# A change to a kernel

A Trainium2 kernel in Tile for eight cores. Each change is traced through the code before it is run; then its result is given, and at the end why.

## The inputs

From the reference program:

~~~python
D_MODEL = 1024
BATCH = 1
SEQ = 256
DEPTH = 2
N_MIXERS = 2
N_POOL_GROUPS = 4
POOL_GROUP = D_MODEL // N_POOL_GROUPS
POOL_WINDOWS = (2, 4, 8, 16)
N_HEADS = 16
QK_NOPE = 64
QK_ROPE = 32
V_HEAD = 64
Q_LORA = D_MODEL // 4
KV_LORA = D_MODEL // 8
ROPE_THETA = 10000.0
D_FF = 11 * D_MODEL // 4
Q_BLOCK = 128
EPS = 1e-6
N_MOD = 9
N_POOL_LAYERS = (DEPTH + 1) // 2
N_MLA_LAYERS = DEPTH // 2
ATTN_SCALE = (QK_NOPE + QK_ROPE) ** -0.5
kernel_name = "hybrid_pool_mla_macaron_encoder"
_drawn_inputs = setup_float32
def setup_float32(seed: int = 0) -> dict:
    key = jax.random.key(0)
    ks = jax.random.split(key, 20)
    n = jax.random.normal
    f32 = jnp.float32
    return {
        "x": n(ks[0], (BATCH, SEQ, D_MODEL), f32),
        "c": n(ks[1], (BATCH, D_MODEL), f32),
        "ada_w": n(ks[2], (DEPTH, D_MODEL, N_MOD * D_MODEL), f32) * (0.5 * D_MODEL ** -0.5),
        "ada_b": n(ks[3], (DEPTH, N_MOD * D_MODEL), f32) * 0.01,
        "norm_g": 1.0 + 0.05 * n(ks[4], (DEPTH, 6, D_MODEL), f32),
        "ffn_w_in": n(ks[5], (DEPTH, 2, D_MODEL, 2 * D_FF), f32) * D_MODEL ** -0.5,
        "ffn_w_out": n(ks[6], (DEPTH, 2, D_FF, D_MODEL), f32) * D_FF ** -0.5,
        "pool_w": n(ks[7], (N_POOL_LAYERS, N_POOL_GROUPS, POOL_GROUP, POOL_GROUP), f32) * POOL_GROUP ** -0.5,
        "pool_b": n(ks[8], (N_POOL_LAYERS, N_POOL_GROUPS, POOL_GROUP), f32) * 0.01,
        "pool_scale": 1.0 + 0.05 * n(ks[9], (N_POOL_LAYERS, D_MODEL), f32),
        "mla_w_in": n(ks[10], (N_MLA_LAYERS, D_MODEL, Q_LORA + KV_LORA + QK_ROPE), f32) * D_MODEL ** -0.5,
        "mla_q_norm": 1.0 + 0.05 * n(ks[11], (N_MLA_LAYERS, Q_LORA), f32),
        "mla_kv_norm": 1.0 + 0.05 * n(ks[12], (N_MLA_LAYERS, KV_LORA), f32),
        "mla_w_uq": n(ks[13], (N_MLA_LAYERS, Q_LORA, N_HEADS, QK_NOPE + QK_ROPE), f32) * Q_LORA ** -0.5,
        "mla_w_uk": n(ks[14], (N_MLA_LAYERS, KV_LORA, N_HEADS, QK_NOPE), f32) * KV_LORA ** -0.5,
        "mla_w_uv": n(ks[15], (N_MLA_LAYERS, KV_LORA, N_HEADS, V_HEAD), f32) * KV_LORA ** -0.5,
        "mla_w_o": n(ks[16], (N_MLA_LAYERS, N_HEADS * V_HEAD, D_MODEL), f32) * (N_HEADS * V_HEAD) ** -0.5,
    }
def setup_float32(seed=0):
    import zlib
    import numpy as np
    out = dict(_drawn_inputs(seed))
    spreads = {}
    factors = {'pool_b': 4.215, 'mla_q_norm': 5.6}
    for name, (base, spread) in spreads.items():
        noise = np.random.default_rng([zlib.crc32(name.encode()), seed]).standard_normal(out[name].shape)
        drawn = base * np.exp(spread * noise) if base else spread * noise
        out[name] = __import__('jax').numpy.asarray(drawn.astype(out[name].dtype))
    for name, factor in factors.items():
        out[name] = (out[name] * factor).astype(out[name].dtype)
    return out
def setup_inputs():
    return {k: jnp.asarray(v).astype(jnp.bfloat16) for k, v in setup_float32(0).items()}
~~~

## The kernel

This version passes the check below. Parts that the changes do not touch are left out, as marked.

~~~python
import math
import numpy as np
from concourse import mybir
import concourse.bass as bass
from concourse.masks import make_identity
ALU = mybir.AluOpType
AF = mybir.ActivationFunctionType
BF = mybir.dt.bfloat16
F32 = mybir.dt.float32
P = 128
NS = 2
TT = 256 // NS
T = TT // 8
HALO = 8
WIN = T + 2 * HALO
NCH = TT + 2 * HALO
NT = NS * T
DFF = 352
FT = ((0, 128), (128, 128), (256, 96))
POOL_WINDOWS = (2, 4, 8, 16)
SCALE = float((64 + 32) ** -0.5)
EPS = 1e-6
SET_LE = "natural_log_exp_and_others"
def input_shard_spec():
    return {"ffn_w_out": (None, None, ("core_a", "core_b", "hbm"), None)}
def _tables():
# ... lines 27 to 31 left out
    for r in range(8):
# ... lines 33 to 35 left out
        tab[r, :, 0:NT] = np.tile(np.concatenate([c, c], 0), (4, 1))
        tab[r, :, NT:2 * NT] = np.tile(np.concatenate([-sn, sn], 0), (4, 1))
# ... lines 38 to 50 left out
def bc(ap, dim, n):
    a = ap.unsqueeze(dim)
    shape = list(a.shape)
    shape[dim] = n
    return a.broadcast_to(shape)
PE, ACT, DVE = "PE", "ACT", "DVE"
GAP = {PE: 200, ACT: 150, DVE: 130}
class Thread:
    def __init__(self, gen, ready):
        self.gen, self.ready, self.want, self.done = gen, ready, None, False
class Driver:
    def __init__(self, warm=None):
        self.free = {PE: 0.0, ACT: 0.0, DVE: 0.0}
        self.warm = warm
        self.dma = 0.0
        self.live = 0
    def run(self, gens):
        threads = [Thread(g, 0.0) for g in gens]
        joins = {}
        def advance(i, th):
            while True:
# ... lines 72 to 79 left out
                elif isinstance(w, tuple) and w[0] == "SEND":
                    self.dma = max(th.ready + 410, self.dma) + w[1]
                    th.ready = self.dma + 380
                elif isinstance(w, tuple) and w[0] == "LOAD":
                    self.dma = max(th.ready + 900, self.dma) + w[1]
                elif isinstance(w, tuple):
                    th.want = w
                    return
                elif isinstance(w, Thread):
                    th.want = w
                    return
# ... lines 91 to 97 left out
        while True:
            for th in list(threads):
                while not th.done and isinstance(th.want, Thread) and th.want.done:
                    th.ready = max(th.ready, th.want.ready)
                    advance(0, th)
            live = [th for th in threads if not th.done and not isinstance(th.want, Thread)]
            if not live:
                break
            live = [th for th in live if len(th.want) < 5 or self.live + th.want[4] <= 5] or live
# ... lines 107 to 110 left out
            start = max(th.ready, self.free[e])
            if e == PE and self.warm:
                idle = start - self.free[e]
                self.warm(int(max(0.0, idle - 100) * 0.65 / 131))
            self.free[e] = start + ns
            th.ready = start + (ns + GAP[e] if len(th.want) == 2 or th.want[2] else 0)
            advance(0, th)
def kernel(tc, ins, outs):
# ... lines 119 to 122 left out
    NTAB = tab_np.shape[1]
    tab_d = nc.inline_tensor(tab_np)
    with (
        tc.sbuf_pool(name="cst", bufs=1) as cst,
        tc.sbuf_pool(name="wk", bufs=1) as wk,
        tc.psum_pool(name="pg", bufs=5) as pg,
        tc.psum_pool(name="pt", bufs=2) as pt,
        tc.psum_pool(name="pw", bufs=1) as pwm,
    ):
        py = pg
        mod_r = [cst.tile([P, 8, 3], F32, name=f"modr{i}") for i in range(6)]
        NPC = 2
        CPP = 8 // NPC
        rv, hall = {}, {}
        for f in range(4):
            w = WIN if f == 0 else T
            for s in range(NS):
                for q in range(NPC):
                    rv[f, s, q] = cst.tile([P, 8, CPP, w], BF, name=f"rv{f}{s}{q}")
                if f > 0:
                    hall[f, s] = cst.tile([P, 8, 8, T], BF, name=f"hall{f}{s}")
        h0 = cst.tile([P, 8, 256 + 2 * HALO], BF, name="h0", tag="h0")
        h0v = [h0[:, :, HALO + s * TT:HALO + (s + 1) * TT] for s in range(NS)]
        ckr = cst.tile([P, 2, 8, NT], BF, name="ckr")
        oall = [[nc.dram_tensor(f"oall{i}", [8, T, 512], BF) for i in range(2)], [cst.tile([T, 8, 512], BF, name=f"oall1{i}") for i in range(2)]]
        shared = [t[:] if not isinstance(t, bass.AP) else t for t in [*mod_r, *rv.values(), *hall.values(), *h0v, ckr, *sum(oall, [])]]
        with tc.collective(replica_groups=groups, shared_outs=shared, sems=len(shared)) as cc, tc.manual_schedule():
            sems = iter(cc.sems)
            def gather(out, in_, pat):
                s = next(sems)
                inc = cc.remote_dma_broadcast_einops(out, in_, remote_sem=s, repeat=pat)
                cc.wait_inc(s, inc, acquire=[out])
            def alltoall(out, in_, pat):
                s = next(sems)
                inc = cc.remote_dma_broadcast_einops(out, in_, remote_sem=s, rearrange=pat)
                cc.wait_inc(s, inc, acquire=[out])
            def load(out, in_, gate=None):
                d = nc.sync.dma_start(out=out, in_=in_)
                if gate is not None:
                    tc.add_manual_dep(d.ins, gate.ins.name, mybir.DependencyInfo(mybir.DependencyClass.Sync, mybir.DependencyReason.DATA), reason="pace the loads")
            queue = []
            def later(cost, out, in_):
                queue.append((cost, out, in_))
            plan = {"m1": 4, "m2": 5, "h1": (3, 0), "m3": 4, "f1": (0, 4), "h2": (0, 0), "f2": (4, 0), "m4": 5}
            def pump(n, gate):
                total = 0
                for _ in range(n):
                    ns, out, in_ = queue.pop(0)
                    load(out, in_, gate)
                    gate = None
                    total += ns
                return "LOAD", total
            cin = cst.tile([27, P], BF, name="cin")
            load(cin[0:8, :], ins["c"][0].rearrange("(k p) -> k p", p=P))
            w2_0 = cst.tile([P, 3, 1024], BF, name="w2_0", tag="w2_0")
# ... lines 178 to 180 left out
            x_in = cst.tile([NT, 1024], BF, name="x_in")
            load(x_in[:], xd.rearrange("(s t) f -> s t f", s=NS)[:, bass.ds(pid * T, T), :])
            ada = [cst.tile([P, 8, 384], BF, name=f"ada{i}", tag=f"ada{i % 3}") for i in range(6)]
            def load_ada(i, fn=later):
                l, sub = i // 3, i % 3
                src = ins["ada_w"][l, :, bass.ds(pid * 384 + sub * 3072, 384)].rearrange("(k p) f -> p k f", p=P)
                fn(2383, ada[i][:], src)
            def now(cost, out, in_):
                load(out, in_)
            load_ada(0, now)
            gin = cst.tile([96, P], BF, name="gin")
            load(gin[:], ins["norm_g"].rearrange("l n (k p) -> (l n k) p", p=P))
            bin_ = [cst.tile([72, P], BF, name=f"bin{l}") for l in range(2)]
            for l in range(2):
                load(bin_[l][:], ins["ada_b"][l].rearrange("(k p) -> k p", p=P))
            tab = cst.tile([P, NTAB], F32, name="tab")
            x_halo = cst.tile([NS * 2 * HALO, 1024], BF, name="x_halo")
            def load_small(gate):
                load(tab[:], tab_d[bass.ds(pid * P, P), :], gate)
                near = xd[bass.ds(pid * T + T, HALO), :]
                near = bass.AP(near.tensor, near.offset, [[(TT - HALO - T) * 1024, 2], [1024, HALO], [1, 1024]])
                load(x_halo[0:2 * HALO, :], near)
                load(x_halo[2 * HALO:3 * HALO, :], xd[bass.ds((pid * T + 256 - HALO) % 256, HALO), :])
                load(x_halo[3 * HALO:4 * HALO, :], xd[bass.ds((pid * T + TT + T) % 256, HALO), :])
            nc.gpsimd.dma_start(out=cin[8:16, :], in_=ins["pool_b"][0].rearrange("g (k p) -> (g k) p", p=P))
            nc.gpsimd.dma_start(out=cin[16:24, :], in_=ins["pool_scale"][0].rearrange("(k p) -> k p", p=P))
            nc.gpsimd.dma_start(out=cin[24:26, :], in_=ins["mla_q_norm"][0].rearrange("(k p) -> k p", p=P))
            nc.gpsimd.dma_start(out=cin[26:27, :], in_=ins["mla_kv_norm"][0].rearrange("(k p) -> k p", p=P))
            w1 = [cst.tile([P, 8, 2, DFF], BF, name=f"w1_{f}", tag=f"w1_{f % 2}") for f in range(4)]
            w2 = [w2_0] + [cst.tile([P, 3, 1024], BF, name=f"w2_{f}", tag=f"w2_{f % 2}") for f in range(1, 4)]
            def load_w1(f, g, fn=later):
                l, i = f // 2, f % 2
                src = ins["ffn_w_in"][l, i, :, bass.ds(pid * DFF + g * 2816, DFF)].rearrange("(k p) f -> p k f", p=P)
                for k in (0, 4):
                    fn(1093, w1[f][:, k:k + 4, g, :], src[:, k:k + 4, :])
            def load_w2(f, fn=later):
                l, i = f // 2, f % 2
                for t, (o, m) in enumerate(FT):
                    if f == 0 and t < 2:
                        continue
                    fn(800, w2[f][0:m, t, :], ins["ffn_w_out"][l, i, o:o + m, :])
# ... lines 222 to 227 left out
            pw = cst.tile([P, 4, 2, 256], BF, name="pw", tag="pw")
# ... lines 229 to 232 left out
            win = cst.tile([P, 8, 416], BF, name="win")
            wuq = cst.tile([P, 2, 16, 96], BF, name="wuq")
            wuk = cst.tile([P, 16, 64], BF, name="wuk")
            wuv = cst.tile([P, 16, 64], BF, name="wuv")
            wo = cst.tile([P, 8, 1024], BF, name="wo")
# ... lines 238 to 243 left out
            for k in range(2):
                later(1192, wuq[:, k, :, :], ins["mla_w_uq"][0].rearrange("(k p) h n -> p k h n", p=P)[:, k, :, :])
            load_ada(4)
            later(794, wuk[:], ins["mla_w_uk"][0])
# ... lines 248 to 254 left out
            ident = cst.tile([P, P], BF, name="ident")
            make_identity(nc, ident[:])
            wz = cst.tile([P, 512], BF, name="wz")
            nc.vector.memset(wz[:], 0.0)
            ones = {}
            for n in (1024, 256, 128):
                ones[n] = cst.tile([P, P], BF, name=f"ones{n}")
                nc.vector.memset(ones[n][:], 1.0 / n)
            eps = cst.tile([P, 1], F32, name="eps")
            nc.vector.memset(eps[:], EPS)
            one = cst.tile([P, 1], F32, name="one")
            nc.vector.memset(one[:], 1.0)
            nc.gpsimd.memset(h0[:, :, 0:HALO], 0.0)
            nc.gpsimd.memset(h0[:, :, HALO + 256:], 0.0)
            nc.scalar.preload_act_table_set(SET_LE)
            def warm(n):
                if n > 0:
                    ps = pwm.tile([P, 256], F32, name="ps_w", tag="w")
                    for _ in range(n):
                        nc.tensor.matmul(ps[:], lhsT=wz[:, 0:P], rhs=wz[:, 0:256], start=True, stop=True)
            prm = cst.tile([P, 268], F32, name="prm")
            C0, G0, B0 = 0, 28, 124
            ps = pt.tile([P, 8], BF, name="ps_c", tag="t")
            nc.tensor.transpose(ps[:], cin[0:8, :], ident[0:8, 0:8])
            cT = cst.tile([P, 8], BF, name="cT")
            cf32 = cst.tile([P, 8], F32, name="cf32")
# ... lines 281 to 286 left out
            def norm_g(l, n):
                return prm[:, G0 + (l * 6 + n) * 8:G0 + (l * 6 + n) * 8 + 8]
            def wait_dma(ns):
                yield "SEND", ns
            def mod_send(i):
                yield PE, 620
                ps = pt.tile([P, 3], F32, name="ps_mod", tag="t")
                for b in range(3):
                    for k in range(8):
                        nc.tensor.matmul(ps[:, b:b + 1], lhsT=ada[i][:, k, b * P:(b + 1) * P], rhs=cT[:, k:k + 1], start=(k == 0), stop=(k == 7))
                yield DVE, 68, True, 400
                loc = cst.tile([P, 3], F32, name=f"modl{i}")
                d = nc.vector.tensor_copy(out=loc[:], in_=ps[:])
                gather(mod_r[i][:], loc[:], "R p f -> S p R f")
                t = yield wait_dma(34)
                return d, t
            def mod_steps(i, use):
                d, t = yield from mod_send(i)
                if f"m{i}" in plan:
                    yield pump(plan[f"m{i}"], d)
                yield t
                yield use
                if i < 5:
                    yield DVE, 450, True, 200
                    mod_use(i)()
            mods = {}
            def mod_use(i, eng=None):
                eng = eng or nc.vector
                l, sub = i // 3, i % 3
                m = cst.tile([P, 24], F32, name=f"mod{i}")
                o = B0 + 72 * l + 24 * sub
                eng.tensor_tensor(out=m[:], in0=mod_r[i][:].rearrange("p r f -> p (r f)"), in1=prm[:, o:o + 24], op=ALU.add)
                a = cst.tile([P, 8], F32 if i else BF, name=f"moda{i}")
                eng.scalar_tensor_tensor(out=a[:], in0=m[:, 8:16], scalar=1.0, in1=norm_g(l, 2 * sub), op0=ALU.add, op1=ALU.mult)
                b = cst.tile([P, 8], BF, name=f"modb{i}")
                eng.tensor_copy(out=b[:], in_=m[:, 0:8])
                cf = cst.tile([P, 8], F32, name=f"modc{i}")
                mods[i] = (a, b, cf)
                def later_part():
                    eng.scalar_tensor_tensor(out=cf[:], in0=m[:, 16:24], scalar=1.0, in1=norm_g(l, 2 * sub + 1), op0=ALU.add, op1=ALU.mult)
                    if sub != 1:
                        eng.tensor_scalar(out=cf[:], in0=cf[:], scalar1=0.5, scalar2=None, op0=ALU.mult)
                return later_part
            MASK0 = 2 * NT + NS * 4 * T
            xw = cst.tile([P, 8, NS, WIN], F32, name="xw")
            xs = [xw[:, :, s, :] for s in range(NS)]
            xo = [xw[:, :, s, HALO:HALO + T] for s in range(NS)]
            ps_x = py.tile([P, 8, NT], BF, name="ps_x", tag="g")
            for j in range(8):
                nc.tensor.transpose(ps_x[:, j, :], x_in[:, j * P:(j + 1) * P], ident[0:NT, 0:NT])
            warm(3)
            sqx = cst.tile([P, 8, NT], BF, name="sqx")
            nc.scalar.activation(sqx[:], ps_x[:], AF.Square)
            ps = pt.tile([P, NT], F32, name="ps_x2", tag="t")
            for k in range(8):
                nc.tensor.matmul(ps[:], lhsT=ones[1024][:], rhs=sqx[:, k, :], start=(k == 0), stop=(k == 7))
            rx = cst.tile([P, NT], F32, name="rx")
            nc.scalar.activation(rx[:], ps[:], AF.Ln, bias=eps[:])
            nc.scalar.activation(rx[:], rx[:], AF.Exp, scale=-0.5)
            xr = cst.tile([P, 8, NT], BF, name="xr")
            nc.vector.tensor_tensor(out=xr[:], in0=ps_x[:], in1=bc(rx[:], 1, 8), op=ALU.mult)
            for s in range(NS):
                nc.scalar.copy(xo[s], ps_x[:, :, s * T:(s + 1) * T])
            g0 = mod_send(0)
# ... lines 351 to 357 left out
            ps = pg.tile([P, 240], BF, name="ps_prm", tag="g")
# ... lines 359 to 362 left out
            nc.vector.tensor_copy(out=prm[:, 28:268], in_=ps[:])
            rest0 = mod_use(0)
            ab0 = mods[0][0]
            hbs = []
            for s in range(NS):
                hb = cst.tile([P, 8, T], BF, name=f"hb0{s}")
                nc.vector.tensor_tensor(out=hb[:], in0=xr[:, :, s * T:(s + 1) * T], in1=bc(ab0[:], 2, T), op=ALU.mult)
                d = nc.vector.tensor_tensor(out=hb[:], in0=hb[:], in1=bc(mods[0][1][:], 2, T), op=ALU.add)
                hbs.append(hb)
            for s, hb in enumerate(hbs):
                gather(h0v[s].rearrange("p c (R t) -> p c R t", R=8), hb[:], "R p c t -> S p c R t")
            pump(1, d)
            load_small(None)
            pump(2, None)
            rest0()
            warm(8)
            def late_setup():
                ps = pt.tile([P, 28], BF, name="ps_prm2", tag="t")
                yield PE, 60
                nc.tensor.transpose(ps[:, 0:27], cin[:], ident[0:27, 0:27])
                yield DVE, 93
                nc.vector.tensor_copy(out=prm[:, 0:27], in_=ps[:, 0:27])
                yield 2000
                yield PE, 300, True, 0, 1
                ps = pg.tile([P, 8, 4, HALO], BF, name="ps_h", tag="g")
                for j in range(8):
                    nc.tensor.transpose(ps[:, j, :, :].rearrange("p a t -> p (a t)"), x_halo[:, j * P:(j + 1) * P], ident[0:NT, 0:NT])
                for s in range(NS):
                    for a in range(2):
                        yield DVE, 135
                        lo = a * (HALO + T)
                        m = tab[:, MASK0 + s * WIN + lo:MASK0 + s * WIN + lo + HALO]
                        nc.vector.tensor_tensor(out=xw[:, :, s, lo:lo + HALO], in0=ps[:, :, (2, 0, 1, 3)[2 * s + a], :], in1=bc(m, 1, 8), op=ALU.mult)
                drv.live -= 1
                nc.gpsimd.tensor_copy(out=rcb[:].rearrange("p s g t -> p (s g t)"), in_=tab[:, 2 * NT:MASK0])
                nc.gpsimd.tensor_copy(out=pbb[:], in_=bc(prm[:, 8:16], 2, T))
                nc.gpsimd.tensor_tensor(out=s2[:], in0=pool_s, in1=pool_s, op=ALU.mult)
                nc.gpsimd.tensor_tensor(out=wones[:], in0=bc(s2[:], 2, P), in1=bc(ones[1024][:], 1, 8), op=ALU.mult)
            rcb = cst.tile([P, NS, 4, T], BF, name="rcb")
            pbb = cst.tile([P, 8, T], BF, name="pbb")
            wones = cst.tile([P, 8, P], BF, name="wones")
            s2 = cst.tile([P, 8], F32, name="s2_")
            def ffn_steps(f, s, pumps=(0, 0)):
                n = NCH if f == 0 else TT
                w = WIN if f == 0 else T
                act = wk.tile([P, 3, n], BF, name="act", tag=f"act{s}")
                order = [(0, 0), (1, 0), (0, 1), (2, 0), (1, 1), (2, 1)] if (f, s) == (0, 0) else [(0, 0), (0, 1), (1, 0), (2, 0), (1, 1), (2, 1)]
                def silu(t, m, ps, p):
                    sg = wk.tile([P, n], BF, name="sg", tag=f"sg{s}{t % 2}")
                    e = wk.tile([P, n], F32, name="e", tag=f"e{s}{t % 2}")
                    yield ACT, 160
                    nc.scalar.activation(e[0:m, :], ps[0:m, :], AF.Exp, scale=-1.0)
                    yield ACT, 300
                    nc.scalar.activation(e[0:m, :], e[0:m, :], AF.Ln, bias=one[0:m, :])
                    yield ACT, 210
                    nc.scalar.activation(sg[0:m, :], e[0:m, :], AF.Exp, scale=-1.0)
                    yield DVE, 215
                    nc.vector.tensor_tensor(out=p[0:m, :], in0=ps[0:m, :], in1=sg[0:m, :], op=ALU.mult)
                    drv.live -= 1
                def gated(t, m, ps, p, th):
                    yield th
                    yield DVE, 215
                    nc.vector.tensor_tensor(out=act[0:m, t, :], in0=ps[0:m, :], in1=p[0:m, :], op=ALU.mult)
                    drv.live -= 1
                def ups(ps, t, o, m, g, k0):
                    for k in range(k0, k0 + 4):
                        rhs = h0[:, k, s * TT:s * TT + NCH] if f == 0 else hall[f, s][:, :, k, :]
                        nc.tensor.matmul(ps[0:m, :], lhsT=w1[f][:, k, g, o:o + m], rhs=rhs, start=(k == 0), stop=(k == 7))
                ths, gates = [], {}
                for t, g in order:
                    o, m = FT[t]
                    for k0 in (0, 4):
                        yield PE, 4 * n * 0.51, False, 150, int(k0 == 0)
                        if k0 == 0:
                            ps = pg.tile([P, n], F32, name="ps_g", tag="g")
                        ups(ps, t, o, m, g, k0)
                        yield 4 * n * 0.51
                    if g == 0:
                        p = wk.tile([P, n], BF, name="gs", tag=f"gs{s}{t}")
                        gates[t] = (p, (yield silu(t, m, ps, p)))
                    else:
                        ths.append((yield gated(t, m, ps, *gates[t])))
                def downs(ps, u, j, ts):
                    for t in ts:
                        m = FT[t][1]
                        nc.tensor.matmul(ps[:, u, :], lhsT=w2[f][0:m, t, j * P:(j + 1) * P], rhs=act[0:m, t, :], start=(t == 0), stop=(t == 2))
                def evac(q, c, nc_, ps, ys, on_act):
                    yield (ACT, 52 + 0.833 * nc_ * 8 * w) if on_act else (DVE, 67 + 133 * nc_ * w // 16)
                    drv.live -= 1
                    src = ps[:]
                    if f == 0:
                        src = bass.AP(src.tensor, src.offset, [list(src.ap[0]), [n, nc_], [T, 8], [1, w]])
                    else:
                        src = src.rearrange("p c (s t) -> p c s t", t=T)
                    dst = ys[:, :, c:c + nc_, :].rearrange("p s c t -> p c s t")
                    last[q] = nc.scalar.copy(dst, src) if on_act else nc.vector.tensor_copy(out=dst, in_=src)
                last = {}
                def send(q, ys, ths):
                    for th in ths:
                        yield th
                    alltoall(rv[f, s, q][:], ys[:], "R p S c t -> S p R c t")
                    t = yield wait_dma(364 if w == T else 728)
                    if pumps[q]:
                        yield pump(pumps[q], last[q])
                    yield t
                snd = []
                for q in range(NPC):
                    ys = wk.tile([P, 8, CPP, w], BF, name="ys", tag=f"ys{s}{q}")
                    ev, first = [], {}
                    if q == 0:
                        yield ths[0]
                        yield ths[1]
                        for c, nc_ in ((0, 2), (2, 1), (3, 1)):
                            yield PE, 2 * n * 0.51, False, 0, 1
                            first[c] = pg.tile([P, nc_, n], F32, name="ps_y", tag="g")
                            downs(first[c], 0, c, (0, 1))
                        yield ths[2]
                    for c, nc_, on_act in ((0, 2, q == 1), (2, 1, True), (3, 1, False)):
                        ns = (3 * nc_ - 2 * (c in first)) * n * 0.51
                        yield PE, ns, False, 0, int(c not in first)
                        ps = first.get(c) or pg.tile([P, nc_, n], F32, name="ps_y", tag="g")
                        for u in range(nc_):
# ... lines 485 to 489 left out
            def mean_sq(sq, w, tag, lhs=None):
                yield PE, 230
                ps = pt.tile([P, w], F32, name="ps_q", tag="t")
                for k in range(8):
                    nc.tensor.matmul(ps[:], lhsT=lhs[:, k, :] if lhs is not None else ones[1024][:], rhs=sq[:, k, :], start=(k == 0), stop=(k == 7))
                yield ACT, 170
                l = wk.tile([P, w], F32, name="ls", tag=f"ls{tag}")
                nc.scalar.activation(l[:], ps[:], AF.Ln, bias=eps[:])
                yield ACT, 120
                r = wk.tile([P, w], BF, name="rs", tag=f"rs{tag}")
                nc.scalar.activation(r[:], l[:], AF.Exp, scale=-0.5)
                return r
            def ysum(f, s, snd):
                w = WIN if f == 0 else T
                ps = None
                for q in range(NPC):
                    yield snd[q]
                    yield PE, 8 * max(26, CPP * w * 0.51)
                    if ps is None:
                        ps = pt.tile([P, 8, w], F32, name="ps_s", tag="t")
                    for r in range(8):
                        nc.tensor.matmul(ps[:, q * CPP:(q + 1) * CPP, :], lhsT=ident[:], rhs=rv[f, s, q][:, r, :, :], start=(r == 0), stop=(r == 7))
                return ps[:]
            def dve(w, half):
                return 67 + 8 * w / (1.92 if half else 0.96)
            def residual(i, s, y, x, w, out=None, cf=None, lhs=None):
                cf = cf or mods[i][2]
                yield ACT, 52 + 6.67 * w, False
                sq = wk.tile([P, 8, w], BF, name="sq", tag=f"sqy{s}{w}")
                nc.scalar.activation(sq[:], y, AF.Square)
                yield DVE, dve(w, False), False
                t = wk.tile([P, 8, w], BF, name="t1", tag=f"t1{s}{w}")
                nc.vector.tensor_tensor(out=t[:], in0=y, in1=bc(cf[:], 2, w), op=ALU.mult)
                if lhs is not None:
                    drv.live -= 1
                yield 52 + 6.67 * w + 150
                r = yield from mean_sq(sq, w, f"y{s}{w}", lhs)
                yield DVE, dve(w, True)
                nc.vector.tensor_tensor(out=t[:], in0=t[:], in1=bc(r[:], 1, 8), op=ALU.mult)
                yield DVE, dve(w, False)
                nc.vector.tensor_tensor(out=x if out is None else out, in0=x, in1=t[:], op=ALU.add)
            def prenorm(i, s, x, w, out, bm=None):
                a, b, _ = mods[i]
                yield ACT, 94 + 6.67 * w, False
                sq = wk.tile([P, 8, w], BF, name="sq", tag=f"sqx{s}{w}")
                nc.scalar.activation(sq[:], x, AF.Square)
                yield DVE, dve(w, False), False
                t = wk.tile([P, 8, w], BF, name="t2", tag=f"t2{s}{w}")
                nc.vector.tensor_tensor(out=t[:], in0=x, in1=bc(a[:], 2, w), op=ALU.mult)
                yield 94 + 6.67 * w + 150
                r = yield from mean_sq(sq, w, f"x{s}{w}")
                yield DVE, dve(w, True)
                nc.vector.tensor_tensor(out=t[:], in0=t[:], in1=bc(r[:], 1, 8), op=ALU.mult)
                yield DVE, dve(w, True)
                return nc.vector.tensor_tensor(out=out, in0=t[:], in1=bc(b[:], 2, w) if bm is None else bm, op=ALU.add)
            def send_h(i, f, s, n):
                hb = wk.tile([P, 8, T], BF, name="hb", tag=f"hb{s}")
                d = yield from prenorm(i, s, xo[s], T, hb[:])
                gather(hall[f, s][:], hb[:], "R p c t -> S p R c t")
                t = yield wait_dma(728)
                if n:
                    yield pump(n, d)
                yield t
            def pool(s, h):
                H = HALO
                tot = wk.tile([P, 8, T], BF, name="tot", tag=f"tot{s}")
                def add(out, a, b):
                    nc.vector.tensor_tensor(out=out, in0=a, in1=b, op=ALU.add)
                yield DVE, 170
                s1 = wk.tile([P, 6, WIN], BF, name="s1", tag=f"s1{s}")
# ... lines 560 to 562 left out
                s2 = wk.tile([P, 4, WIN], BF, name="s2", tag=f"s2{s}")
# ... lines 564 to 566 left out
                s3 = wk.tile([P, 2, WIN], BF, name="s3", tag=f"s3{s}")
# ... lines 568 to 574 left out
                nc.vector.tensor_tensor(out=tot[:], in0=tot[:], in1=h[:, :, H:H + T], op=ALU.subtract)
                yield PE, 16 * 27 + 60, True, 0, 1
                ps = py.tile([P, 8, T], F32, name="ps_p", tag="g")
                nc.tensor.matmul(ps[:].rearrange("p c t -> p (c t)"), lhsT=ident[:], rhs=pbb[:].rearrange("p c t -> p (c t)"), start=True, stop=False)
                for g in range(4):
                    for do in range(2):
                        j = 2 * g + do
                        for k in range(2):
                            nc.tensor.matmul(ps[:, j, :], lhsT=pw[:, g, k, do * P:(do + 1) * P], rhs=tot[:, 2 * g + k, :], start=False, stop=(k == 1 and j == 7))
                return ps[:]
            hm = cst.tile([P, 8, NT], BF, name="hm")
            cfp = cst.tile([P, 8], F32, name="cfp")
            bms = {}
            setup = {}
            def setup_done(i):
                while i not in setup:
                    yield ACT, 0, True, 300
                yield setup[i]
            krw = cst.tile([P, 8, 2, 4, 32], BF, name="krw")
            bd = cst.tile([P, 4, 4, NT], BF, name="bd")
            nc.gpsimd.memset(bd[:], 0.0)
            wukT = cst.tile([P, 8, P], BF, name="wukT")
            late = {}
            def prep_k():
                nc.gpsimd.tensor_copy(out=krw[:, :, 0, :, :], in_=bc(win[:, :, 384:416], 2, 4))
                nc.gpsimd.tensor_copy(out=krw[:, :, 1, :, 0:16], in_=bc(win[:, :, 400:416], 2, 4))
                nc.gpsimd.tensor_copy(out=krw[:, :, 1, :, 16:32], in_=bc(win[:, :, 384:400], 2, 4))
            def prep_q():
                wqn = late["wqn"] = cst.tile([P, 2, 16, 64], BF, name="wqn", tag="h0")
                wqr = late["wqr"] = cst.tile([P, 2, 2, 2, 8, 32], BF, name="wqr", tag="pw")
                nc.gpsimd.tensor_copy(out=wqn[:], in_=wuq[:, :, :, 0:64])
                for k in range(2):
                    for v, parts in enumerate((((0, 32, 64),), ((0, 16, 80), (16, 32, 64)))):
                        for lo, hi, o in parts:
                            nc.gpsimd.tensor_copy(out=wqr[:, k, v, :, :, lo:hi].rearrange("p b a r -> p a b r"), in_=wuq[:, k, :, o:o + hi - lo].rearrange("p (a b) r -> p a b r", b=2))
            def prep_pool():
                yield 3000
                yield DVE, 0, True, 0
                prep_k()
                yield 5500
                yield DVE, 0, True, 0
                prep_q()
            def prep_uk():
                for a in (0, 4):
                    yield PE, 230, True, 0, 1
                    ps = pg.tile([P, 4, P], BF, name="ps_wuk", tag="g")
                    for j in range(4):
                        nc.tensor.transpose(ps[:, j, :], wuk[:, 2 * (a + j):2 * (a + j) + 2, :].rearrange("p h n -> p (h n)"), ident[:])
                    yield (DVE, 600, False) if a == 0 else (ACT, 478)
                    if a == 0:
                        nc.vector.tensor_copy(out=wukT[:, a:a + 4, :], in_=ps[:])
                    else:
                        nc.scalar.copy(wukT[:, a:a + 4, :], ps[:])
                    drv.live -= 1
            def stream0(s):
# ... lines 630 to 638 left out
                if s == 0:
                    nc.gpsimd.tensor_tensor(out=cfp[:], in0=mods[1][2][:], in1=pool_s, op=ALU.mult)
                    for u in range(NS):
                        bms[u] = cst.tile([P, 8, WIN], BF, name=f"bm{u}")
                        nc.gpsimd.tensor_tensor(out=bms[u][:], in0=bc(mods[1][1][:], 2, WIN), in1=bc(tab[:, MASK0 + u * WIN:MASK0 + (u + 1) * WIN], 1, 8), op=ALU.mult)
                h = wk.tile([P, 8, WIN], BF, name="hp", tag=f"hp{s}")
                yield from prenorm(1, s, xs[s], WIN, h[:], bm=bms[s][:])
# ... lines 646 to 669 left out
            lsc = cst.tile([P, 1], F32, name="lsc")
            nc.gpsimd.memset(lsc[:], math.log(SCALE))
            ql = cst.tile([P, 16, NT], BF, name="ql")
            ckk = cst.tile([P, 2, P], BF, name="ckk")
            pay = cst.tile([P, 2, NT], BF, name="pay")
            ol = cst.tile([P, 16, NT], BF, name="ol")
            ob = cst.tile([P, 8, NT], BF, name="ob")
            box = {}
            def attn_kv(ps_c, ps_k):
                yield 200
                yield ACT, 80, False
                sq = wk.tile([P, NT], BF, name="sq", tag="sqkv")
                nc.scalar.activation(sq[:], ps_c[:], AF.Square)
                k1 = wk.tile([P, 2, NT], F32, name="k1")
# ... lines 684 to 689 left out
                ps = pt.tile([P, NT], F32, name="ps_q", tag="t")
# ... lines 691 to 694 left out
                r = wk.tile([P, NT], F32, name="rs", tag="rskv")
# ... lines 696 to 705 left out
                ps = pt.tile([P, 2, P], BF, name="ps_ck", tag="t")
# ... lines 707 to 710 left out
            def attn_rq(ps_q):
                yield 200
                yield ACT, 105
                sq = wk.tile([P, 2, NT], BF, name="sq", tag="sqq")
                nc.scalar.activation(sq[:], ps_q[:], AF.Square)
                yield PE, 55
                ps = pt.tile([P, NT], F32, name="ps_q", tag="t")
# ... lines 718 to 720 left out
                r = box["rq"] = wk.tile([P, NT], F32, name="rs", tag="rsq")
# ... lines 722 to 724 left out
                cs = box["cs"] = wk.tile([P, 2, NT], F32, name="cs")
                yield DVE, 200
                nc.vector.tensor_tensor(out=cs[:], in0=tab[:, 0:2 * NT].rearrange("p (a t) -> p a t", a=2), in1=bc(r[:], 1, 2), op=ALU.mult)
            def attn_rope(ps_qr):
                q1 = wk.tile([P, 2, 4, NT], BF, name="q1")
                for v in range(2):
                    yield DVE, 202
                    nc.vector.tensor_tensor(out=q1[:, v, :, :], in0=ps_qr[:, v, :, :], in1=bc(box["cs"][:, v, :], 1, 4), op=ALU.mult)
                for j in range(4):
                    sl = slice(32 * j, 32 * j + 32)
                    if j < 2:
                        yield DVE, 135, False
                    (nc.vector if j < 2 else nc.gpsimd).tensor_tensor(out=bd[sl, :, j, :], in0=q1[sl, 0, :, :], in1=q1[sl, 1, :, :], op=ALU.add)
                yield 270
            def attn_group(g, kv):
                yield PE, 220
                ps = pg.tile([P, 256], F32, name="ps_sc", tag="g")
                nc.tensor.matmul(ps[:], lhsT=ql[:, 4 * g:4 * g + 4, :].rearrange("p a b -> p (a b)"), rhs=ckr[:, 0, :, :], start=True, stop=False)
                nc.tensor.matmul(ps[:], lhsT=bd[:, g, :, :].rearrange("p a b -> p (a b)"), rhs=ckr[:, 1, :, :], start=False, stop=True)
                nmx = wk.tile([P, 1], F32, name="nmx", tag=f"nmx{g}")
# ... lines 745 to 747 left out
                pn = wk.tile([P, 256], BF, name="pn", tag=f"pn{g}")
                sm = wk.tile([P, 1], F32, name="sm", tag=f"sm{g}")
# ... lines 750 to 753 left out
                dg = wk.tile([P, P], BF, name="dg", tag=f"dg{g}")
                nc.vector.tensor_scalar(out=dg[:], in0=ident[:], scalar1=sm[:], scalar2=None, op0=ALU.mult)
                yield PE, 115
                pst = py.tile([P, 2, P], F32, name="ps_pt", tag="g")
                for kt in range(2):
                    nc.tensor.matmul(pst[:, kt, :], lhsT=pn[:, kt * P:(kt + 1) * P], rhs=dg[:], start=True, stop=True)
                pT = wk.tile([P, 2, P], BF, name="pT", tag=f"pT{g}")
                yield ACT, 264
                nc.scalar.copy(pT[:], pst[:])
                yield kv
                yield PE, 115
                pso = pt.tile([P, 4, NT], F32, name="ps_ol", tag="t")
                for kt in range(2):
                    nc.tensor.matmul(pso[:].rearrange("p a b -> p (a b)"), lhsT=ckk[:, kt, :], rhs=pT[:, kt, :], start=(kt == 0), stop=(kt == 1))
                yield DVE, 202
                nc.vector.tensor_copy(out=ol[:, 4 * g:4 * g + 4, :], in_=pso[:])
                yield PE, 110
                h = g % 2
                if f"pso{h}" not in box:
                    box[f"pso{h}"] = pg.tile([P, 4, NT], F32, name="ps_o", tag="g")
# ... lines 774 to 776 left out
            def mod5_use():
                yield DVE, 450, True, 0
                mod_use(5)()
            def attention():
                yield PE, 16 * 30, False
                ps_q = pg.tile([P, 2, NT], F32, name="ps_lq", tag="g")
                for o in range(2):
# ... lines 784 to 786 left out
                def attn_cq():
                    yield 200
                    yield DVE, 135
                    nc.vector.tensor_tensor(out=cq[:], in0=ps_q[:], in1=bc(qn_g, 2, NT), op=ALU.mult)
                cq = wk.tile([P, 2, NT], BF, name="cq")
                cqt = yield attn_cq()
                rq = yield attn_rq(ps_q)
                yield PE, 24 * 30, False
                ps_c = pg.tile([P, NT], F32, name="ps_c", tag="g")
                ps_k = pg.tile([P, 2, NT], F32, name="ps_k", tag="g")
                for o in range(3):
                    for k in range(8):
                        w = win[:, k, 256:384] if o == 0 else krw[:, k, o - 1, :, :].rearrange("p a b -> p (a b)")
                        nc.tensor.matmul(ps_c[:] if o == 0 else ps_k[:, o - 1, :], lhsT=w, rhs=hm[:, k, :], start=(k == 0), stop=(k == 7))
                yield 24 * 30
                kv = yield attn_kv(ps_c, ps_k)
                yield cqt
                yield PE, 16 * 30, True, 200
                ps_qn = py.tile([P, 8, NT], F32, name="ps_qn", tag="g")
                for j in range(8):
                    for k in range(2):
                        nc.tensor.matmul(ps_qn[:, j, :], lhsT=late["wqn"][:, k, 2 * j:2 * j + 2, :].rearrange("p a b -> p (a b)"), rhs=cq[:, k, :], start=(k == 0), stop=(k == 1))
                yield PE, 16 * 27, False
                ps_qr = pg.tile([P, 2, 4, NT], F32, name="ps_qr", tag="g")
                for v in range(2):
                    for g in range(4):
                        for k in range(2):
                            nc.tensor.matmul(ps_qr[:, v, g, :], lhsT=late["wqr"][:, k, v, g // 2, 4 * (g % 2):4 * (g % 2) + 4, :].rearrange("p a b -> p (a b)"), rhs=cq[:, k, :], start=(k == 0), stop=(k == 1))
                yield rq
                yield DVE, 335
                qn = wk.tile([P, 8, NT], BF, name="qn")
                nc.vector.tensor_tensor(out=qn[:], in0=ps_qn[:], in1=bc(box["rq"][:], 1, 8), op=ALU.mult)
                rope = yield attn_rope(ps_qr)
                for par in range(2):
                    yield PE, 8 * 27, False
                    ps_ql = (py, pg)[par].tile([P, 8, NT], F32, name="ps_ql", tag="g")
                    sl = slice(64 * par, 64 * par + 64)
                    for j in range(8):
                        nc.tensor.matmul(ps_ql[:, j, :], lhsT=wukT[sl, j, :], rhs=qn[sl, j, :], start=True, stop=True)
                    yield 8 * 27 + GAP[PE]
                    yield ACT, 264, False
                    nc.scalar.copy(ql[:, 8 * par:8 * par + 8, :], ps_ql[:])
                yield mod_steps(5, 0)
# ... lines 830 to 834 left out
                ps_ym = box["ym"] = py.tile([P, 8, NT], F32, name="ps_ym", tag="g")
                for h in range(2):
# ... lines 837 to 840 left out
                    if h == 1:
                        yield mod5_use()
                    yield PE, 32 * 27
                    if h == 0:
                        nc.tensor.matmul(ps_ym[:].rearrange("p a b -> p (a b)"), lhsT=wz[:, 0:P], rhs=wz[:, 0:256], start=True, stop=False)
                    for j in range(8):
                        for k in range(4 * h, 4 * h + 4):
                            nc.tensor.matmul(ps_ym[:, j, :], lhsT=wo[:, k, j * P:(j + 1) * P], rhs=ob[:, k, :], start=False, stop=(h == 1 and j == 7 and k == 7))
            drv = Driver(warm)
            drv.run([attention()])
            ps_ym = box["ym"]
            def stream1(s):
# ... lines 853 to 857 left out
                xb = wk.tile([P, 8, T], BF, name="xb", tag=f"xb{s}")
                y = yield from ysum(3, s, snd)
                yield from residual(5, s, y, xo[s], T, out=xb[:])
                if s == 0:
                    while "snd1" not in box:
                        yield ACT, 0, True, 300
                    for th in box["snd1"]:
                        yield th
                for i in range(2):
                    yield PE, 200, False
                    ps = (py, pt)[i].tile([T, 4, P], BF, name="ps_out", tag="gt"[i])
                    for j in range(4):
                        nc.tensor.transpose(ps[:, j, :], xb[:, 4 * i + j, :], ident[:])
                    yield 300
                    ot = wk.tile([T, 512], BF, name="ot", tag=f"ot{s}{i}")
# ... lines 873 to 883 left out
~~~

## The check

Each version is built for the chip and then run in the instruction-level simulator with its race detector on. The run must end, and the outputs must be finite and agree with the reference within bounds. A version can fail by a data race, a semaphore race, a deadlock, NaN or inf, wrong values, a read of memory that it has not written, or a refusal by the build. The simulator fills memory that was never written with NaN and refuses most reads of bytes that still belong to an earlier tile. Tile gives a tile its slot at its first write; tiles of one tag take their slots in the order in which the code first writes them, while other ready work may be reordered; a deadlock over slots is found when the kernel is built.

## Change 1, to the kernel above

~~~diff
--- before.py
+++ after.py
@@ -140,12 +140,13 @@
                 for q in range(NPC):
                     rv[f, s, q] = cst.tile([P, 8, CPP, w], BF, name=f"rv{f}{s}{q}")
                 if f > 0:
-                    hall[f, s] = cst.tile([P, 8, 8, T], BF, name=f"hall{f}{s}")
-        h0 = cst.tile([P, 8, 256 + 2 * HALO], BF, name="h0", tag="h0")
-        h0v = [h0[:, :, HALO + s * TT:HALO + (s + 1) * TT] for s in range(NS)]
+                    for q in range(2):
+                        hall[f, s, q] = cst.tile([P, 8, 4, T], BF, name=f"hall{f}{s}{q}")
+        h0 = [cst.tile([P, 4, 256 + 2 * HALO], BF, name=f"h0{q}", tag=f"h0{q}") for q in range(2)]
+        h0v = {(q, s): h0[q][:, :, HALO + s * TT:HALO + (s + 1) * TT] for q in range(2) for s in range(NS)}
         ckr = cst.tile([P, 2, 8, NT], BF, name="ckr")
         oall = [[nc.dram_tensor(f"oall{i}", [8, T, 512], BF) for i in range(2)], [cst.tile([T, 8, 512], BF, name=f"oall1{i}") for i in range(2)]]
-        shared = [t[:] if not isinstance(t, bass.AP) else t for t in [*mod_r, *rv.values(), *hall.values(), *h0v, ckr, *sum(oall, [])]]
+        shared = [t[:] if not isinstance(t, bass.AP) else t for t in [*mod_r, *rv.values(), *hall.values(), *h0v.values(), ckr, *sum(oall, [])]]
         with tc.collective(replica_groups=groups, shared_outs=shared, sems=len(shared)) as cc, tc.manual_schedule():
             sems = iter(cc.sems)
             def gather(out, in_, pat):
@@ -264,8 +265,9 @@
             nc.vector.memset(eps[:], EPS)
             one = cst.tile([P, 1], F32, name="one")
             nc.vector.memset(one[:], 1.0)
-            nc.gpsimd.memset(h0[:, :, 0:HALO], 0.0)
-            nc.gpsimd.memset(h0[:, :, HALO + 256:], 0.0)
+            for q in range(2):
+                nc.gpsimd.memset(h0[q][:, :, 0:HALO], 0.0)
+                nc.gpsimd.memset(h0[q][:, :, HALO + 256:], 0.0)
             nc.scalar.preload_act_table_set(SET_LE)
             def warm(n):
                 if n > 0:
@@ -369,8 +371,9 @@
                 nc.vector.tensor_tensor(out=hb[:], in0=xr[:, :, s * T:(s + 1) * T], in1=bc(ab0[:], 2, T), op=ALU.mult)
                 d = nc.vector.tensor_tensor(out=hb[:], in0=hb[:], in1=bc(mods[0][1][:], 2, T), op=ALU.add)
                 hbs.append(hb)
-            for s, hb in enumerate(hbs):
-                gather(h0v[s].rearrange("p c (R t) -> p c R t", R=8), hb[:], "R p c t -> S p c R t")
+            for q in range(2):
+                for s, hb in enumerate(hbs):
+                    gather(h0v[q, s].rearrange("p c (R t) -> p c R t", R=8), hb[:, 4 * q:4 * q + 4, :], "R p c t -> S p c R t")
             pump(1, d)
             load_small(None)
             pump(2, None)
@@ -406,7 +409,11 @@
                 n = NCH if f == 0 else TT
                 w = WIN if f == 0 else T
                 act = wk.tile([P, 3, n], BF, name="act", tag=f"act{s}")
-                order = [(0, 0), (1, 0), (0, 1), (2, 0), (1, 1), (2, 1)] if (f, s) == (0, 0) else [(0, 0), (0, 1), (1, 0), (2, 0), (1, 1), (2, 1)]
+                if (f, s) == (0, 0):
+                    order = [(0, 0, 0), (1, 0, 0), (0, 0, 4), (1, 0, 4), (2, 0, 0), (2, 0, 4)] + [(t, 1, k0) for t in range(3) for k0 in (0, 4)]
+                else:
+                    order = [(0, 0, 0), (0, 1, 0), (0, 0, 4), (0, 1, 4)] + [(t, g, k0) for t, g in ((1, 0), (2, 0), (1, 1), (2, 1)) for k0 in (0, 4)]
+                banks = {}
                 def silu(t, m, ps, p):
                     sg = wk.tile([P, n], BF, name="sg", tag=f"sg{s}{t % 2}")
                     e = wk.tile([P, n], F32, name="e", tag=f"e{s}{t % 2}")
@@ -426,17 +433,19 @@
                     drv.live -= 1
                 def ups(ps, t, o, m, g, k0):
                     for k in range(k0, k0 + 4):
-                        rhs = h0[:, k, s * TT:s * TT + NCH] if f == 0 else hall[f, s][:, :, k, :]
+                        rhs = h0[k // 4][:, k % 4, s * TT:s * TT + NCH] if f == 0 else hall[f, s, k // 4][:, :, k % 4, :]
                         nc.tensor.matmul(ps[0:m, :], lhsT=w1[f][:, k, g, o:o + m], rhs=rhs, start=(k == 0), stop=(k == 7))
                 ths, gates = [], {}
-                for t, g in order:
+                for t, g, k0 in order:
                     o, m = FT[t]
-                    for k0 in (0, 4):
-                        yield PE, 4 * n * 0.51, False, 150, int(k0 == 0)
-                        if k0 == 0:
-                            ps = pg.tile([P, n], F32, name="ps_g", tag="g")
-                        ups(ps, t, o, m, g, k0)
-                        yield 4 * n * 0.51
+                    yield PE, 4 * n * 0.51, False, 150, int(k0 == 0)
+                    if k0 == 0:
+                        banks[t, g] = pg.tile([P, n], F32, name="ps_g", tag="g")
+                    ps = banks[t, g]
+                    ups(ps, t, o, m, g, k0)
+                    yield 4 * n * 0.51
+                    if k0 == 0:
+                        continue
                     if g == 0:
                         p = wk.tile([P, n], BF, name="gs", tag=f"gs{s}{t}")
                         gates[t] = (p, (yield silu(t, m, ps, p)))
@@ -545,8 +554,10 @@
             def send_h(i, f, s, n):
                 hb = wk.tile([P, 8, T], BF, name="hb", tag=f"hb{s}")
                 d = yield from prenorm(i, s, xo[s], T, hb[:])
-                gather(hall[f, s][:], hb[:], "R p c t -> S p R c t")
-                t = yield wait_dma(728)
+                for q in range(2):
+                    gather(hall[f, s, q][:], hb[:, 4 * q:4 * q + 4, :], "R p c t -> S p R c t")
+                t = yield wait_dma(364)
+                yield wait_dma(364)
                 if n:
                     yield pump(n, d)
                 yield t
@@ -600,9 +611,10 @@
                 nc.gpsimd.tensor_copy(out=krw[:, :, 1, :, 0:16], in_=bc(win[:, :, 400:416], 2, 4))
                 nc.gpsimd.tensor_copy(out=krw[:, :, 1, :, 16:32], in_=bc(win[:, :, 384:400], 2, 4))
             def prep_q():
-                wqn = late["wqn"] = cst.tile([P, 2, 16, 64], BF, name="wqn", tag="h0")
+                wqn = late["wqn"] = [cst.tile([P, 16, 64], BF, name=f"wqn{k}", tag=f"h0{k}") for k in range(2)]
                 wqr = late["wqr"] = cst.tile([P, 2, 2, 2, 8, 32], BF, name="wqr", tag="pw")
-                nc.gpsimd.tensor_copy(out=wqn[:], in_=wuq[:, :, :, 0:64])
+                for k in range(2):
+                    nc.gpsimd.tensor_copy(out=wqn[k][:], in_=wuq[:, k, :, 0:64])
                 for k in range(2):
                     for v, parts in enumerate((((0, 32, 64),), ((0, 16, 80), (16, 32, 64)))):
                         for lo, hi, o in parts:
@@ -805,7 +817,7 @@
                 ps_qn = py.tile([P, 8, NT], F32, name="ps_qn", tag="g")
                 for j in range(8):
                     for k in range(2):
-                        nc.tensor.matmul(ps_qn[:, j, :], lhsT=late["wqn"][:, k, 2 * j:2 * j + 2, :].rearrange("p a b -> p (a b)"), rhs=cq[:, k, :], start=(k == 0), stop=(k == 1))
+                        nc.tensor.matmul(ps_qn[:, j, :], lhsT=late["wqn"][k][:, 2 * j:2 * j + 2, :].rearrange("p a b -> p (a b)"), rhs=cq[:, k, :], start=(k == 0), stop=(k == 1))
                 yield PE, 16 * 27, False
                 ps_qr = pg.tile([P, 2, 4, NT], F32, name="ps_qr", tag="g")
                 for v in range(2):
~~~

### Trace

1. The diff, hunk by hunk.
- `hall[f, s]` [P,8,8,T] becomes `hall[f, s, q]` [P,8,4,T]. `h0` becomes two [P,4,272] tiles with tags `h00`/`h01`. `h0v` is keyed `(q, s)`, and `shared` and `sems` grow.
- The halo memsets loop over q.
- The initial `gather` runs four times on halves of `hb`.
- `order` becomes (t, g, k0) triples, with a `banks` dict added.
- `ups` indexes `k // 4`, `k % 4`. The loop does one half per trip and finishes at k0 = 4.
- `send_h` makes two gathers and two modelled waits, and joins one.
- `wqn` becomes two [P,16,64] tiles in tags `h00`/`h01`, and its copy and `ps_qn` matmul follow.

2. Shapes. T=16, TT=128, NCH=144. `h0v[q, s]` is [P,4,128], and the rearrange to `p c R t` gives [P,4,8,16], against `hb[:, 4*q:4*q+4, :]`, [P,4,16] times 8 ranks. `hall[f, s, q]` is [P,8,4,16], matching "S p R c t". At k=0, 3, 4, 7 the reader takes tile 0 chunk 0, tile 0 chunk 3, tile 1 chunk 0, tile 1 chunk 3. Sender half q holds chunks 4q to 4q+3, so names and bytes agree. The rhs widths are 144 and 8*16=128, as before.

3. Semaphores. `shared` counts 6 `mod_r`, 16 `rv`, 12 `hall`, 4 `h0v`, 1 `ckr` and 4 `oall`: 43, where it was 35. Each new gather takes its own `next(sems)`: 4 for `h0`, and 3 × 2 × 2 = 12 for `hall`. The extra supply equals the extra use, 8. Does any wait count two transfers? Each gather calls `cc.wait_inc(s, inc, acquire=[out])` on a private semaphore, so no. The total is under the 256 semaphores on the core, of which some are reserved.

4. Halo and `h0` reads. Stream 0 reads columns 0..143 and stream 1 reads 128..271. Columns 0..7 and 264..271 come from the two memsets per tile. Columns 8..135 and 136..263 come from the s=0 and s=1 gathers. Both q tiles receive both, and every gather is issued before the feed-forward matmuls. No byte is left unwritten.

5. `send_h` keeps `t` from the first `wait_dma(364)` and drops the second thread. Can a matmul then read half 1 too early? `wait_dma` yields only `"SEND"`, which changes modelled times in `Driver`. The real wait is the `wait_inc` acquire on `hall[f, s, 1]`, made at the gather. Early placement stalls the matmul and does not race it. Since `hb` is a tracked source of both sends, its next use under `hb{s}` waits for both.

6. `wqn`. The two new tiles take 2048 bytes each in slots of 4*272*2 = 2176, so total space is unchanged. `wqn[k]` is written from `wuq[:, k, :, 0:64]` and read as `[:, 2*j:2*j+2, :]`, 128 columns. It holds the same values as before. It is first written in `prep_q`, while `h0` is last read by the f=0 ups. The line spawning `prep_pool` is not printed, so its exact place is not known; the diff does not put the last ups behind it.

7. PSUM accumulation. In stream (0,0) groups (0,0) and (1,0) are open at once. Does one `start` clear the other's bits? The Trainium skill's PSUM page says that a first matmul clears one 2 KiB bank over its quadrants. Each `ps_g` is its own `pg` tile, 144*4 = 576 bytes padded to a bank. The groups therefore sit in different banks and neither disturbs the other. Each gets k=0 with start and k=7 with stop, in order.

8. Bindings. `ps = banks[t, g]` is set each trip and passed to `silu` or `gated` as an argument. Order (0,0): (0,0,4) and (1,0,4) fill `gates[0]` and `gates[1]`, then (2,0,4) fills `gates[2]`, and the g=1 groups follow. Other order: (0,0,4) sets `gates[0]` before (0,1,4) uses it. `ths` is still ordered t=0, 1, 2, so `downs(..., (0, 1))` after `ths[0]` and `ths[1]` holds.

9. Bank deadlock. Can the five `pg` slots be held by groups that need another slot? A k0=4 half asks for 0 new, so the filter always lets it run. An ups stream wanting its second bank holds one unfinished group. A downs stream wanting its third holds two. That is 3 together, below 5. Completed gate and up banks are freed by `silu` and `gated`, which take no `pg` slot. No printed cycle uses up the pool.

10. Scratch tags. `e` and `sg` use `t % 2`, so t=0 and t=2 share `e00` with one slot. Could `silu(2)` write `e` before `silu(0)` has issued its last read? ACT is in order, so that would deadlock. One half costs 4*144*0.51 = 294. With `silu(0)` spawned at T and PE uncontended, `silu(1)` comes at T+294 and `silu(2)` at T+882. Formerly `silu(2)` came at T+1764.

11. ACT by hand, earliest start first: silu0 Exp 0–160, silu1 Exp 294–454, silu0 Ln 454–754, silu1 Ln 754–1054. Then silu0's last Exp (ready 904) and silu2's first Exp (ready 882) can both start at 1054. The choice lies in the unprinted lines of `run`. If ties go to the older thread, silu0 goes first and the slot is free. If ties go by readiness, PE alternates between the two streams when both are ready; each half then takes about 588, which puts silu2 near T+1764, after silu0 is done. The suspicion survives only if stream 1 is late and ties go by readiness.

12. The same tags in the other order. `silu(0)` to `silu(2)` spans (0,1,4), two (1,0) halves and two (2,0) halves: five halves, 1470 at n=144 and 1305 at n=128. silu0's last Exp is issued well before either. That closes.

13. Weighing. Data, semaphores, banks, shapes and tile reuse all hold. The riskiest access is the `e` write of `silu(2)` in stream (0,0), a possible slot deadlock that depends on a selection rule not printed; on likely rules silu0 goes first. The riskiest new read, `hall[f, s, 1]`, is closed by `cc.wait_inc(s, inc, acquire=[out])`. The forecast is a pass, with deadlock as the main alternative.

Verdict before the run: it passes the check (chance of passing: 70 in 100).

### Result

The version deadlocked.

~~~text
concourse.bass_interp.DeadlockException: Deadlock detected!
Tile e_400 (needed by I-402, InstActivation from kernel.py::421) is waiting for a slot of tag 'e00' of pool 'wk' (bufs=1); all of that tag's slots are held by e_376.
Tile ps_g_427 (needed by I-428, InstMatmult from kernel.py::437) is waiting for a slot of tag 'g' of pool 'pg' (bufs=5); all of that tag's slots are held by ps_g_360, ps_g_365, ps_g_386, ps_g_403, ps_g_415.
If the tiles on a line above must be live at the same time, raise bufs= for their tag or give some of them another tag.
Core 0, ins I-408, InstActivation from kernel.py::425 deadlocked waiting for instruction I-402, InstActivation from kernel.py::421 to start in instruction I-408
Core 0, ins I-413, InstActivation from kernel.py::423 deadlocked waiting for instruction I-402, InstActivation from kernel.py::421 to complete in instruction I-413
Core 0, ins I-413, InstActivation from kernel.py::423 deadlocked waiting for instruction I-408, InstActivation from kernel.py::425 to start in instruction I-413
Core 0, ins I-414, InstTensorTensor from kernel.py::427 deadlocked waiting for instruction I-408, InstActivation from kernel.py::425 to complete in instruction I-414
Core 0, ins I-420, InstActivation from kernel.py::425 deadlocked waiting for instruction I-413, InstActivation from kernel.py::423 to start in instruction I-420
Core 0, ins I-421, InstActivation from kernel.py::425 deadlocked waiting for instruction I-413, InstActivation from kernel.py::423 to complete in instruction I-421
Core 0, ins I-421, InstActivation from kernel.py::425 deadlocked waiting for instruction I-420, InstActivation from kernel.py::425 to start in instruction I-421
Core 0, ins I-426, InstTensorTensor from kernel.py::427 deadlocked waiting for instruction I-420, InstActivation from kernel.py::425 to complete in instruction I-426
[cut]
~~~

## Trying a fix

Steps 10 and 11 named it. I-402 is the first Exp of `silu(2)`, whose `e_400` needs `e00`, held by `e_376`; I-420, the final Exp of `silu(0)`, stands behind it on ACT. A repair must emit `silu(2)` after `silu(0)`; a join does so without extra SBUF.

~~~diff
--- before.py
+++ after.py
@@ -418,4 +418,6 @@
                     sg = wk.tile([P, n], BF, name="sg", tag=f"sg{s}{t % 2}")
                     e = wk.tile([P, n], F32, name="e", tag=f"e{s}{t % 2}")
+                    if t == 2:
+                        yield gates[0][1]
                     yield ACT, 160
                     nc.scalar.activation(e[0:m, :], ps[0:m, :], AF.Exp, scale=-1.0)
~~~

Tile assigns the slot at the first write, and that write is now emitted after the last readers of the t = 0 `e` and `sg`. `gates[0]` is filled in both orders before `silu(2)` starts, and `silu(0)` needs no `pg` slot, so the join closes no cycle. The join can hold the third gate bank longer. A bank deadlock hidden by the first one remains the main risk; buffers and semaphores are unchanged. A pass is likely. Chance of passing: 86 in 100.

The patched version passed the check.

The pass confirms the cause. The patch cures the fault for the check; it was not run on a chip. "A repair must emit `silu(2)` after `silu(0)`" is too strong: separate slots for t=2 would also remove this wait, if SBUF has room. In every call of `ffn_steps` the join emits all of `silu(2)` after the multiply of `silu(0)`. The reuse of `e` needs only the last Exp of `silu(0)` to be emitted first; the multiply reads `sg`, not `e`.

## Why change 1 failed

In a tag with one slot, the first write of the later tile waits for the last read of the earlier one. Here both are ScalarE instructions, so the read must be emitted first, because `tc.manual_schedule()` keeps that engine's instructions in the order written. Before the change, group (0,1) stood between groups (1,0) and (2,0) in stream (0,0), and no halves were interleaved, which gave `silu(0)` time to finish. Nothing in the code guaranteed it.

On a chip. The build stops while the instructions are being ordered, so no program exists and nothing reaches a chip.

The trace in hindsight. Steps 10 and 11 reached the right tag and the right pair, then step 11 set them aside on scheduling. Its own figures put readiness at 882 for the new Exp and 904 for the old last Exp, so safety rested on a choice rule that is not printed. Step 11's "The suspicion survives only if stream 1 is late and ties go by readiness" was too narrow a basis for closing it. Step 13's "Data, semaphores, banks, shapes and tile reuse all hold" was false for tile reuse, and its "on likely rules silu0 goes first" did not hold: the messages show I-402 ahead of I-420 on ACT. Deadlock should have led the forecast.

Step 9 counted banks alone and did not carry the scalar stall into them. "`silu` and `gated`, which take no `pg` slot" ignores that `silu` needs an `e` slot before it can release a bank. The patched version leaves the bank count and `order` unchanged and passes, so the full `g` tag was a consequence.

To carry over. When a reordering brings two users of a single-slot tag closer together, check that the last read of the earlier tile is issued before the first write of the later one on the same in-order queue. If only modelled times separate them, count a deadlock as the leading risk.
